# S5 chunk-state scan: the prompt sequence moved to the GPSIMD engine, with the latent sequence as one loop on the Vector engine

A Trainium2 kernel in raw Bass, reviewed for correctness before it was run.

## The reference

~~~python
import math, functools
import jax, jax.numpy as jnp
from jax import lax
import numpy as np
D_MODEL = 1024
BATCH = 1
SEQ = 128
DEPTH = 2
DEC_BATCH = 1
DEC_SEQ = 512
PAST_LEN = 128
GRID_W = 64
N_MIXERS = 2
N_ATTN_LAYERS = (DEPTH + 1) // 2
N_SSM_LAYERS = DEPTH // 2
N_HEADS = 16
N_KV_HEADS = 4
HEAD_DIM = 64
Q_WIDTH = N_HEADS * HEAD_DIM
KV_WIDTH = N_KV_HEADS * HEAD_DIM
WINDOW = 128
BLOCK = 128
ROPE_BASE = 10000.0
SSM_WIDTH = D_MODEL
SSM_GROUP = 16
N_GROUPS = SSM_WIDTH // SSM_GROUP
STATE = 64
SSM_CHUNK = 128
D_FF = -(-8 * D_MODEL // (3 * 256)) * 256
DN_ALPHA = (2 * DEPTH) ** 0.25
DN_BETA = (8 * DEPTH) ** -0.25
LN_EPS = 1e-5
NEG_INF = -1e30
kernel_name = "hybrid_swa_s5_diffusion_step"
def layer_norm(x, g, b):
    xf = x.astype(jnp.float32)
    mu = jnp.mean(xf, -1, keepdims=True)
    var = jnp.mean(jnp.square(xf - mu), -1, keepdims=True)
    return ((xf - mu) * lax.rsqrt(var + LN_EPS) * g + b).astype(x.dtype)
def ada_params(cvec, w, b):
    m = (jax.nn.silu(cvec) @ w + b).reshape(cvec.shape[0], 6, 1, D_MODEL)
    return [m[:, i] for i in range(6)]
def modulate(x, shift, scale):
    return x * (1 + scale) + shift
def swiglu(h, w1, w3, w2):
    return (jax.nn.silu(h @ w1) * (h @ w3)) @ w2
def trunk_layer(x, mods, mixer, ln_g, ln_b, w1, w3, w2):
    sh1, sc1, g1, sh2, sc2, g2 = mods
    out, extra = mixer(modulate(x, sh1, sc1))
    x = layer_norm(DN_ALPHA * x + g1 * out, ln_g[0], ln_b[0])
    x = layer_norm(DN_ALPHA * x + g2 * swiglu(modulate(x, sh2, sc2), w1, w3, w2), ln_g[1], ln_b[1])
    return x, extra
def split_qkv(h, w):
    n, t, _ = h.shape
    qkv = h @ w
    q = qkv[..., :Q_WIDTH].reshape(n, t, N_HEADS, HEAD_DIM)
    k = qkv[..., Q_WIDTH:Q_WIDTH + KV_WIDTH].reshape(n, t, N_KV_HEADS, HEAD_DIM)
    v = qkv[..., Q_WIDTH + KV_WIDTH:].reshape(n, t, N_KV_HEADS, HEAD_DIM)
    return q, k, v
def sink_softmax(s, sink):
    m = jnp.maximum(jnp.max(s, -1, keepdims=True), sink)
    p = jnp.exp(s - m)
    return p / (jnp.sum(p, -1, keepdims=True) + jnp.exp(sink - m))
def axial_rope_angles(t):
    n_rows = t // GRID_W
    row = jnp.repeat(jnp.arange(n_rows, dtype=jnp.float32), GRID_W)
    col = (jnp.arange(t) % GRID_W).astype(jnp.float32)
    nfreq = HEAD_DIM // 4
    inv = jnp.power(ROPE_BASE, -jnp.arange(nfreq, dtype=jnp.float32) / nfreq)
    return row[:, None] * inv, col[:, None] * inv
def rotate_half(x, ang):
    x1, x2 = jnp.split(x, 2, -1)
    c = jnp.cos(ang)[None, :, None, :].astype(x.dtype)
    s = jnp.sin(ang)[None, :, None, :].astype(x.dtype)
    return jnp.concatenate([x1 * c - x2 * s, x1 * s + x2 * c], -1)
def apply_axial_rope(x, ang_row, ang_col):
    xr, xc = jnp.split(x, 2, -1)
    return jnp.concatenate([rotate_half(xr, ang_row), rotate_half(xc, ang_col)], -1)
def context_attention(q, k, v, sink):
    n, L = q.shape[:2]
    g = N_HEADS // N_KV_HEADS
    qb = q.reshape(n, L // BLOCK, BLOCK, N_KV_HEADS, g, HEAD_DIM).swapaxes(0, 1)
    sink_b = sink.astype(jnp.float32).reshape(1, N_KV_HEADS, g, 1, 1)
    scale = HEAD_DIM ** -0.5
    def one_block(qj):
        s = jnp.einsum('nqkgd,nskd->nkgqs', qj, k, preferred_element_type=jnp.float32) * scale
        p = sink_softmax(s, sink_b).astype(v.dtype)
        return jnp.einsum('nkgqs,nskd->nqkgd', p, v)
    o = lax.map(one_block, qb)
    return o.swapaxes(0, 1).reshape(n, L, Q_WIDTH)
def latent_attention(q_rot, q_plain, k_rot, v, k_ctx, v_ctx, sink):
    n, t = q_rot.shape[:2]
    g = N_HEADS // N_KV_HEADS
    L = k_ctx.shape[1]
    kp = jnp.pad(k_rot, ((0, 0), (BLOCK, BLOCK), (0, 0), (0, 0)))
    vp = jnp.pad(v, ((0, 0), (BLOCK, BLOCK), (0, 0), (0, 0)))
    sink_b = sink.astype(jnp.float32).reshape(1, N_KV_HEADS, g, 1, 1)
    scale = HEAD_DIM ** -0.5
    q_offs = jnp.arange(BLOCK)
    k_offs = jnp.arange(3 * BLOCK) - BLOCK
    def one_block(j):
        start = j * BLOCK
        qr = lax.dynamic_slice_in_dim(q_rot, start, BLOCK, axis=1).reshape(n, BLOCK, N_KV_HEADS, g, HEAD_DIM)
        qp = lax.dynamic_slice_in_dim(q_plain, start, BLOCK, axis=1).reshape(n, BLOCK, N_KV_HEADS, g, HEAD_DIM)
        kj = lax.dynamic_slice_in_dim(kp, start, 3 * BLOCK, axis=1)
        vj = lax.dynamic_slice_in_dim(vp, start, 3 * BLOCK, axis=1)
        qpos = start + q_offs
        kpos = start + k_offs
        valid = (kpos[None, :] >= 0) & (kpos[None, :] < t) & (jnp.abs(qpos[:, None] - kpos[None, :]) <= WINDOW)
        s_loc = jnp.einsum('nqkgd,nskd->nkgqs', qr, kj, preferred_element_type=jnp.float32) * scale
        s_loc = jnp.where(valid, s_loc, NEG_INF)
        s_ctx = jnp.einsum('nqkgd,nskd->nkgqs', qp, k_ctx, preferred_element_type=jnp.float32) * scale
        p = sink_softmax(jnp.concatenate([s_ctx, s_loc], -1), sink_b).astype(v.dtype)
        return (jnp.einsum('nkgqs,nskd->nqkgd', p[..., :L], v_ctx)
                + jnp.einsum('nkgqs,nskd->nqkgd', p[..., L:], vj))
    o = lax.map(one_block, jnp.arange(t // BLOCK))
    return o.swapaxes(0, 1).reshape(n, t, Q_WIDTH)
def ctx_attn_mixer(h, w_qkv_a, w_o_a, sink_a):
    q, k, v = split_qkv(h, w_qkv_a)
    return context_attention(q, k, v, sink_a) @ w_o_a, (k, v)
def lat_attn_mixer(h, k_ctx, v_ctx, ang_row, ang_col, w_qkv_a, w_o_a, sink_a):
    q, k, v = split_qkv(h, w_qkv_a)
    o = latent_attention(apply_axial_rope(q, ang_row, ang_col), q,
                         apply_axial_rope(k, ang_row, ang_col), v, k_ctx, v_ctx, sink_a)
    return o @ w_o_a, None
def s5_discretise(lam_re, lam_im, log_dt, b_re, b_im):
    lam_re = lam_re.astype(jnp.float32)
    lam_im = lam_im.astype(jnp.float32)
    dt = jnp.exp(log_dt.astype(jnp.float32))[:, None]
    mag = jnp.exp(lam_re * dt)
    a_re = mag * jnp.cos(lam_im * dt)
    a_im = mag * jnp.sin(lam_im * dt)
    den = lam_re ** 2 + lam_im ** 2
    nr, ni = a_re - 1.0, a_im
    coef_re = ((nr * lam_re + ni * lam_im) / den)[..., None]
    coef_im = ((ni * lam_re - nr * lam_im) / den)[..., None]
    b_re = b_re.astype(jnp.float32)
    b_im = b_im.astype(jnp.float32)
    bb_re = coef_re * b_re - coef_im * b_im
    bb_im = coef_re * b_im + coef_im * b_re
    return a_re, a_im, bb_re, bb_im
def complex_linear_combine(e1, e2):
    a1r, a1i, b1r, b1i = e1
    a2r, a2i, b2r, b2i = e2
    return (a2r * a1r - a2i * a1i, a2r * a1i + a2i * a1r,
            a2r * b1r - a2i * b1i + b2r, a2r * b1i + a2i * b1r + b2i)
def s5_direction(u, h0_re, h0_im, lam_re, lam_im, log_dt, b_re, b_im, c_re, c_im, reverse):
    a_re, a_im, bb_re, bb_im = s5_discretise(lam_re, lam_im, log_dt, b_re, b_im)
    c_re = c_re.astype(jnp.float32)
    c_im = c_im.astype(jnp.float32)
    n, t = u.shape[:2]
    if reverse:
        u = jnp.flip(u, 1)
    uc = u.reshape(n, t // SSM_CHUNK, SSM_CHUNK, N_GROUPS, SSM_GROUP).swapaxes(0, 1)
    a_r = jnp.broadcast_to(a_re[None, None], (SSM_CHUNK, 1, N_GROUPS, STATE))
    a_i = jnp.broadcast_to(a_im[None, None], (SSM_CHUNK, 1, N_GROUPS, STATE))
    def chunk(carry, u_blk):
        hr, hi = carry
        bu_r = jnp.einsum('ncgm,gpm->cngp', u_blk, bb_re)
        bu_i = jnp.einsum('ncgm,gpm->cngp', u_blk, bb_im)
        bu_r = bu_r.at[0].add(a_re * hr - a_im * hi)
        bu_i = bu_i.at[0].add(a_re * hi + a_im * hr)
        _, _, sr, si = lax.associative_scan(complex_linear_combine, (a_r, a_i, bu_r, bu_i), axis=0)
        y = jnp.einsum('cngp,gmp->ncgm', sr, c_re) - jnp.einsum('cngp,gmp->ncgm', si, c_im)
        return (sr[-1], si[-1]), y
    (hr, hi), ys = lax.scan(chunk, (h0_re.astype(jnp.float32), h0_im.astype(jnp.float32)), uc)
    y = ys.swapaxes(0, 1).reshape(n, t, N_GROUPS, SSM_GROUP)
    if reverse:
        y = jnp.flip(y, 1)
    return y, hr, hi
def s5_mixer(h, h0_re, h0_im, w_in, lam_re, lam_im, log_dt, b_re, b_im, c_re, c_im, d_skip, w_glu, w_out):
    n, t, _ = h.shape
    u = (h @ w_in).astype(jnp.float32).reshape(n, t, N_GROUPS, SSM_GROUP)
    y_f, hfr, hfi = s5_direction(u, h0_re[:, 0], h0_im[:, 0], lam_re[0], lam_im[0], log_dt[0],
                                 b_re[0], b_im[0], c_re[0], c_im[0], False)
    y_b, hbr, hbi = s5_direction(u, h0_re[:, 1], h0_im[:, 1], lam_re[1], lam_im[1], log_dt[1],
                                 b_re[1], b_im[1], c_re[1], c_im[1], True)
    y = y_f + y_b + d_skip.astype(jnp.float32).reshape(N_GROUPS, SSM_GROUP) * u
    y = jax.nn.gelu(y.reshape(n, t, SSM_WIDTH)).astype(h.dtype)
    val, gate = jnp.split(y @ w_glu, 2, -1)
    out = (val * jax.nn.sigmoid(gate)) @ w_out
    return out, (jnp.stack([hfr, hbr], 1), jnp.stack([hfi, hbi], 1))
def setup_inputs(seed: int = 0) -> dict:
    key = jax.random.key(seed)
    ks = jax.random.split(key, 32)
    f32 = jnp.float32
    def nrm(k, shape, std):
        return std * jax.random.normal(k, shape, f32)
    n_idx = jnp.arange(STATE, dtype=f32)
    lam_shape = (N_SSM_LAYERS, 2, N_GROUPS, STATE)
    return {
        "x_prompt": nrm(ks[0], (BATCH, SEQ, D_MODEL), 1.0),
        "x_sample": nrm(ks[1], (DEC_BATCH, DEC_SEQ, D_MODEL), 1.0),
        "cache_k": nrm(ks[2], (DEC_BATCH, N_ATTN_LAYERS, PAST_LEN, N_KV_HEADS, HEAD_DIM), 1.0),
        "cache_v": nrm(ks[3], (DEC_BATCH, N_ATTN_LAYERS, PAST_LEN, N_KV_HEADS, HEAD_DIM), 1.0),
        "state_ssm_re": nrm(ks[4], (DEC_BATCH, N_SSM_LAYERS, 2, N_GROUPS, STATE), 0.3),
        "state_ssm_im": nrm(ks[5], (DEC_BATCH, N_SSM_LAYERS, 2, N_GROUPS, STATE), 0.3),
        "c": nrm(ks[6], (DEC_BATCH, D_MODEL), 1.0),
        "c_ctx": nrm(ks[7], (D_MODEL,), 1.0),
        "w_ada": nrm(ks[8], (DEPTH, D_MODEL, 6 * D_MODEL), 0.5 * D_MODEL ** -0.5),
        "b_ada": nrm(ks[9], (DEPTH, 6 * D_MODEL), 0.02),
        "ln_g": 1.0 + nrm(ks[10], (DEPTH, 2, D_MODEL), 0.02),
        "ln_b": nrm(ks[11], (DEPTH, 2, D_MODEL), 0.02),
        "w_qkv": nrm(ks[12], (N_ATTN_LAYERS, D_MODEL, Q_WIDTH + 2 * KV_WIDTH), D_MODEL ** -0.5),
        "w_o": nrm(ks[13], (N_ATTN_LAYERS, Q_WIDTH, D_MODEL), DN_BETA * Q_WIDTH ** -0.5),
        "attn_sink": nrm(ks[14], (N_ATTN_LAYERS, N_HEADS), 0.5),
        "ssm_w_in": nrm(ks[15], (N_SSM_LAYERS, D_MODEL, SSM_WIDTH), D_MODEL ** -0.5),
        "ssm_lam_re": -0.5 + nrm(ks[16], lam_shape, 0.01),
        "ssm_lam_im": math.pi * n_idx + nrm(ks[17], lam_shape, 0.01),
        "ssm_log_dt": jax.random.uniform(ks[18], (N_SSM_LAYERS, 2, N_GROUPS), f32,
                                         minval=math.log(1e-3), maxval=math.log(1e-1)),
        "ssm_b_re": nrm(ks[19], (N_SSM_LAYERS, 2, N_GROUPS, STATE, SSM_GROUP), (2 * SSM_GROUP) ** -0.5),
        "ssm_b_im": nrm(ks[20], (N_SSM_LAYERS, 2, N_GROUPS, STATE, SSM_GROUP), (2 * SSM_GROUP) ** -0.5),
        "ssm_c_re": nrm(ks[21], (N_SSM_LAYERS, 2, N_GROUPS, SSM_GROUP, STATE), STATE ** -0.5),
        "ssm_c_im": nrm(ks[22], (N_SSM_LAYERS, 2, N_GROUPS, SSM_GROUP, STATE), STATE ** -0.5),
        "ssm_d": nrm(ks[23], (N_SSM_LAYERS, SSM_WIDTH), 1.0),
        "ssm_w_glu": nrm(ks[24], (N_SSM_LAYERS, SSM_WIDTH, 2 * SSM_WIDTH), SSM_WIDTH ** -0.5),
        "ssm_w_out": nrm(ks[25], (N_SSM_LAYERS, SSM_WIDTH, D_MODEL), DN_BETA * SSM_WIDTH ** -0.5),
        "ffn_w1": nrm(ks[26], (DEPTH, D_MODEL, D_FF), D_MODEL ** -0.5),
        "ffn_w3": nrm(ks[27], (DEPTH, D_MODEL, D_FF), D_MODEL ** -0.5),
        "ffn_w2": nrm(ks[28], (DEPTH, D_FF, D_MODEL), DN_BETA * D_FF ** -0.5),
    }
def reference(x_prompt, x_sample, cache_k, cache_v, state_ssm_re, state_ssm_im, c, c_ctx,
              w_ada, b_ada, ln_g, ln_b, w_qkv, w_o, attn_sink,
              ssm_w_in, ssm_lam_re, ssm_lam_im, ssm_log_dt, ssm_b_re, ssm_b_im,
              ssm_c_re, ssm_c_im, ssm_d, ssm_w_glu, ssm_w_out,
              ffn_w1, ffn_w3, ffn_w2):
    def ssm_params(s):
        return (ssm_w_in[s], ssm_lam_re[s], ssm_lam_im[s], ssm_log_dt[s], ssm_b_re[s], ssm_b_im[s],
                ssm_c_re[s], ssm_c_im[s], ssm_d[s], ssm_w_glu[s], ssm_w_out[s])
    y = x_prompt
    zeros_state = jnp.zeros((x_prompt.shape[0], 2, N_GROUPS, STATE), jnp.float32)
    new_k, new_v, new_sr, new_si = [], [], [], []
    for l in range(DEPTH):
        mods = ada_params(c_ctx[None, :], w_ada[l], b_ada[l])
        if l % N_MIXERS == 0:
            a = l // N_MIXERS
            mixer = functools.partial(ctx_attn_mixer, w_qkv_a=w_qkv[a], w_o_a=w_o[a], sink_a=attn_sink[a])
        else:
            s = l // N_MIXERS
            mixer = functools.partial(s5_mixer, h0_re=zeros_state, h0_im=zeros_state,
                                      **dict(zip(('w_in', 'lam_re', 'lam_im', 'log_dt', 'b_re', 'b_im',
                                                  'c_re', 'c_im', 'd_skip', 'w_glu', 'w_out'), ssm_params(s))))
        y, extra = trunk_layer(y, mods, mixer, ln_g[l], ln_b[l], ffn_w1[l], ffn_w3[l], ffn_w2[l])
        if l % N_MIXERS == 0:
            new_k.append(extra[0])
            new_v.append(extra[1])
        else:
            new_sr.append(extra[0])
            new_si.append(extra[1])
    y_prompt = y
    z = x_sample
    ang_row, ang_col = axial_rope_angles(x_sample.shape[1])
    for l in range(DEPTH):
        mods = ada_params(c, w_ada[l], b_ada[l])
        if l % N_MIXERS == 0:
            a = l // N_MIXERS
            mixer = functools.partial(lat_attn_mixer, k_ctx=cache_k[:, a], v_ctx=cache_v[:, a],
                                      ang_row=ang_row, ang_col=ang_col,
                                      w_qkv_a=w_qkv[a], w_o_a=w_o[a], sink_a=attn_sink[a])
        else:
            s = l // N_MIXERS
            mixer = functools.partial(s5_mixer, h0_re=state_ssm_re[:, s], h0_im=state_ssm_im[:, s],
                                      **dict(zip(('w_in', 'lam_re', 'lam_im', 'log_dt', 'b_re', 'b_im',
                                                  'c_re', 'c_im', 'd_skip', 'w_glu', 'w_out'), ssm_params(s))))
        z, _ = trunk_layer(z, mods, mixer, ln_g[l], ln_b[l], ffn_w1[l], ffn_w3[l], ffn_w2[l])
    y_sample = z
    new_cache_k = jnp.stack(new_k, axis=1)
    new_cache_v = jnp.stack(new_v, axis=1)
    new_state_re = jnp.stack(new_sr, axis=1)
    new_state_im = jnp.stack(new_si, axis=1)
    return (y_prompt, y_sample, new_cache_k, new_cache_v, new_state_re, new_state_im)
_drawn_inputs = setup_inputs
def setup_inputs(seed=0):
    import zlib
    import numpy as np
    out = dict(_drawn_inputs(seed))
    spreads = {}
    factors = {'cache_k': 8.0,
     'cache_v': 8.0,
     'state_ssm_re': 7.498,
     'state_ssm_im': 7.562,
     'attn_sink': 45.435,
     'ssm_lam_re': 19.71,
     'ssm_c_re': 6.615,
     'ssm_c_im': 6.737}
    for name, (base, spread) in spreads.items():
        noise = np.random.default_rng([zlib.crc32(name.encode()), seed]).standard_normal(out[name].shape)
        drawn = base * np.exp(spread * noise) if base else spread * noise
        out[name] = __import__('jax').numpy.asarray(drawn.astype(out[name].dtype))
    for name, factor in factors.items():
        out[name] = (out[name] * factor).astype(out[name].dtype)
    return out
~~~

## The kernel before

This version passed the check below.

Parts that the change does not touch are left out, as marked.

~~~python
from contextlib import ExitStack, nullcontext
import numpy as np
import concourse.bass as bass
from concourse import mybir
ACT = mybir.ActivationFunctionType
ALU = mybir.AluOpType
F32 = mybir.dt.float32
F32R = mybir.dt.float32r
P = 128
D = 1024
KT = D // P
CTX = 128
LAT = 512
TOK = CTX + LAT
HALF = TOK // 2
FF = 2816
HEADS = 16
KV_HEADS = 4
HD = 64
GROUPS = 64
GCH = 16
STATE = 64
CHUNK = 8
NCHUNK = TOK // CHUNK
CCH = CTX // CHUNK
LCH = LAT // CHUNK
ALPHA = 4.0 ** 0.25
LN_EPS = 1e-5
SCALE = HD ** -0.5
NEG = -1e30
SLOTS = 4
MODQ = 6 * KT
QUAD = P // SLOTS
PHASES = [(0, 8), (8, 8), (16, 6)]
assert sum(_n for _, _n in PHASES) * P == FF
STAGES = [("qkv", 12), ("wo", 8)]
# ... lines 37 to 41 left out
BASE, COUNT = {}, {}
# ... lines 43 to 46 left out
PANELS = _at
ADA = 2 * MODQ
ADA_FIRST, ADA_SECOND = 2 * KT, MODQ + 2 * KT
ADA_SECOND_AT, ADA_THIRD_AT = BASE["wo"] + SLOTS, BASE["glu"] + SLOTS
ADA_APART = ADA_FIRST - SLOTS
# ... lines 52 to 58 left out
ITEMS = GROUPS // 4
ITEM_AT = {("up00", 3): 0, ("up00", 4): 1, ("up00", 5): 2, ("up00", 6): 3, ("down00", 0): 4,
           ("up01", 0): 5, ("up01", 2): 6, ("up01", 3): 7, ("up01", 4): 8, ("up01", 5): 9, ("up01", 6): 10,
           ("down01", 0): 11, ("up02", 0): 12, ("up02", 2): 13, ("up02", 3): 14, ("up02", 4): 15}
KERNELS_AFTER = {("up00", 2): 0, ("up00", 3): 1, ("up00", 4): 2, ("up00", 5): 3, ("up00", 6): 4, ("down00", 0): 5,
                 ("up01", 1): 6, ("up01", 2): 7, ("up01", 3): 8, ("up01", 4): 9, ("up01", 5): 10, ("up01", 6): 11,
                 ("down01", 0): 12, ("up02", 1): 13, ("up02", 2): 14, ("up02", 3): 15}
UNROLLED = ("up00", "up01", "up02", "down00", "down01")
SUMS_AFTER = {("up00", 4): 0, ("up00", 5): 1, ("up00", 6): 2, ("up00", 7): 3, ("down00", 0): 4, ("up01", 0): 5,
# ... lines 68 to 87 left out
class Chain:
# ... lines 89 to 96 left out
    def enter(self, i, per):
        self.i, self.per, self.start = i, per, self.n
    def leave(self, trips):
        assert self.n - self.start == self.per, (self.n - self.start, self.per)
        self.n, self.i = self.start + self.per * trips, None
def hybrid_step(nc, I, O):
    ctx = ExitStack()
    with ctx:
        def psum(name, shape):
            return ctx.enter_context(nc.psum_tensor(name, shape, F32))
        def sem(name):
            return ctx.enter_context(nc.semaphore(name))
        top = [((nc.sbuf_base + 63) // 64) * 64]
        def place(name, shape, dt=F32, at=None):
            size = int(np.prod(shape[1:])) * 4
            size = (size + 31) // 32 * 32
            where = top[0] if at is None else at
            t = nc.alloc_sbuf_tensor_at(name, shape, dt, offset=where)
            if at is None:
                top[0] += size
            return t, where + size
        def sb(name, shape, dt=F32):
            return place(name, shape, dt)[0]
        X = sb("X", [P, KT, TOK])
        RAW = sb("RAW", [P, SLOTS, KT, P])
        WH = sb("WH", [P, SLOTS, KT, P], F32R)
        WL = sb("WL", [P, SLOTS, KT, P], F32R)
        IDENT = sb("IDENT", [P, P])
        MEANW = sb("MEANW", [P, P])
        ONE = sb("ONE", [P, 2])
        PV1 = sb("PV1", [P, P])
        PV2 = sb("PV2", [P, 56])
        MODS = sb("MODS", [P, 2, MODQ, 2])
        SC = sb("SC", [P, KT, QUAD])
        SUMS = sb("SUMS", [P, GCH])
        FOLD = sb("FOLD", [P, KT, 2])
        NS = sb("NS", [P, 6, 5])
        rows_at = top[0]
        ROWS = sb("ROWS", [P, SLOTS * P])
        mt_at = top[0]
        MT = sb("MT", [P, 2, 2, P])
        XH = sb("XH", [P, KT, TOK], F32R)
        xl_at = top[0]
        XL = sb("XL", [P, KT, TOK], F32R)
        AR, AI = sb("AR", [P, 2, GROUPS]), sb("AI", [P, 2, GROUPS])
# ... lines 142 to 163 left out
        ADA_BUF = [RAW[:, :].rearrange("p u k m -> p u (k m)").rearrange("p u (k n) -> p u k n", k=2),
# ... lines 165 to 211 left out
        LAM_DMAS, SSM_DMAS = 6, 12
        ENT, e = place("ENT", [P, 2, GROUPS, NCHUNK], at=xh_at)
        U8, e = place("U8", [P, GROUPS, NCHUNK], at=common_end)
        ST, st_end = place("ST", [P, TOK // CHUNK + 2, 2, GROUPS], at=common_end + 4 * KT * TOK)
        UT, _e = place("UT", [P, KT, TOK], at=common_end + 4 * KT * TOK)
        YC, e = place("YC", [NCHUNK, 2, CHUNK, P], at=common_end + 4 * KT * TOK)
# ... lines 218 to 221 left out
        TOEP, e = place("TOEP", [P, 2, 8, P], at=e)
        SC1, e = place("SC1", [P, 2, 2, GROUPS], at=e)
        SC2, e = place("SC2", [P, 2, 2, GROUPS], at=e)
        FIN, e = place("FIN", [GROUPS, 2, P], at=e)
        assert e <= nc.sbuf_usable_end, (e, nc.sbuf_usable_end)
        B_SCR = nc.dram_tensor("b_scratch", (ITEMS, P, 8 * P), F32, kind="Internal").ap()
        C_SCR = nc.dram_tensor("c_scratch", (ITEMS, P, 8 * P), F32, kind="Internal").ap()
        M_SCR = nc.dram_tensor("m_scratch", (2, 2, SLOTS, MODQ * P), F32, kind="Internal").ap()
        K_SCR = nc.dram_tensor("k_scratch", (GROUPS, 2 * GCH, 15 * GCH), F32, kind="Internal").ap()
        U_SCR = nc.dram_tensor("u_scratch", (D, TOK), F32, kind="Internal").ap()
# ... lines 232 to 235 left out
        PS = psum("PS", [P, 8, 512])
        PSF = PS[:, :, :].rearrange("p b n -> p (b n)")
# ... lines 238 to 263 left out
        rows_read = sem("rows_read")
        rows_out = sem("rows_out")
        rows_t = sem("rows_t")
        mt_in = sem("mt_in")
        mods_ps = sem("mods_ps")
        mods_read = sem("mods_read")
        ada_done = sem("ada_done")
        x_t = sem("x_t")
        x_ready = sem("x_ready")
        xm_ready = sem("xm_ready")
        xh_ready = sem("xh_ready")
        xl_ready = sem("xl_ready")
        ln_sum, ln_mean, ln_cent = sem("ln_sum"), sem("ln_mean"), sem("ln_cent")
        ln_pivot, ln_s, ln_rs, ln_wide = sem("ln_pivot"), sem("ln_s"), sem("ln_rs"), sem("ln_wide")
        ln_m, ln_off, ln_var = sem("ln_m"), sem("ln_off"), sem("ln_var")
        ln_sq, ln_sqsum, ln_ms, ln_std = sem("ln_sq"), sem("ln_sqsum"), sem("ln_ms"), sem("ln_std")
        ln_y, ln_x = sem("ln_y"), sem("ln_x")
        out_t, out_a, out_v = sem("out_t"), sem("out_a"), sem("out_v")
        out_dma = sem("out_dma")
        kv_out = sem("kv_out")
        (att_t, att_kv, att_qrot, att_s, att_max, att_stat, att_exp, att_p, att_tr, att_pt,
         att_pv, att_oh, att_ol) = [sem("att_" + x) for x in (
             "t", "kv", "qrot", "s", "max", "stat", "exp", "p", "tr", "pt", "pv", "oh", "ol")]
        ATTN_DMAS = 5
        (lam_in, ssm_in, ssm_a, ssm_v, ssm_t, bb_ready, g_ready, kern_ps, ks_copied, ks_ready, bp_ready, bt_ps, bt_ready,
         inc_ps, inc_a, inc_v, scan_t, scan_done, ent_a, ent_v, y_ps, y_ready, yt_ps, fin_ps,
         fin_ready, fin_out, gelu_done, gelu_hi, gelu_lo) = [sem("s5_" + x) for x in (
             "lam_in", "in", "a", "v", "t", "bb", "g", "kern_ps", "ks_copied", "ks", "bp", "bt_ps", "bt",
             "inc_ps", "inc_a", "inc_v", "scan_t", "scan", "ent_a", "ent_v", "y_ps", "y", "yt_ps",
             "fin_ps", "fin", "fin_out", "gelu", "gelu_hi", "gelu_lo")]
        cp_out = [sem(f"s5_cp_out{u}") for u in range(2)]
        bt_out, ks_out = sem("s5_bt_out"), sem("s5_ks_out")
        u_out, u_in = [[sem(f"s5_u_{x}{half}") for half in range(2)] for x in ("out", "in")]
        bt_in = [sem(f"s5_bt_in{u}") for u in range(2)]
        cp_in = [sem(f"s5_cp_in{u}") for u in range(2)]
        pchain = Chain(nc.gpsimd, pool_chain)
        def loop(eng, trips):
            return eng.Fori(0, trips) if trips > 1 else nullcontext(0)
        def panel_parts(name, i, u):
            full = RAW[:, u, :, :]
            if name == "qkv":
                w = I["w_qkv"][0].rearrange("(k p) n -> p k n", p=P)
                if isinstance(i, int) and i == 2:
                    return [(full, w[:, :, D + P * u:D + P * u + P])]
                return [(RAW[:, u, :, HD * h:HD * h + HD], w[:, :, bass.ds(512 * i + 256 * h + HD * u, HD)])
                        for h in range(2)]
            if name == "wo":
                w = I["w_o"][0].rearrange("(b h j d) n -> b h d j n", b=2, h=2, j=4)
                return [(RAW[HD * h:HD * h + HD, u, 4 * b:4 * b + 4, :], w[b, h][:, :, bass.ds(512 * i + P * u, P)])
                        for b in range(2) for h in range(2)]
            if name.startswith("up"):
                layer, ph = int(name[2]), int(name[3])
                w = I["ffn_w1" if u % 2 == 0 else "ffn_w3"][layer].rearrange("(k p) n -> p k n", p=P)
                return [(full, w[:, :, bass.ds(PHASES[ph][0] * P + 256 * i + P * (u // 2), P)])]
            if name.startswith("down"):
                layer, ph = int(name[4]), int(name[5])
                f0, n = PHASES[ph]
                w = I["ffn_w2"][layer].rearrange("(k p) n -> p k n", p=P)
                return [(RAW[:, u, 0:n, :], w[:, f0:f0 + n, bass.ds(512 * i + P * u, P)])]
            if name == "glu":
                w = I["ssm_w_glu"][0].rearrange("(k p) (v c n) -> p k v c n", p=P, v=2, n=P)
                src = w[:, :, 1 - u % 2, bass.ds(2 * i + u // 2, 1), :]
                return [(full, src.rearrange("p k a n -> p k (a n)"))]
            w = I["ssm_w_in" if name == "win" else "ssm_w_out"][0].rearrange("(k p) n -> p k n", p=P)
            return [(full, w[:, :, bass.ds(512 * i + P * u, P)])]
        def load_turn(sp, name, i, first=False, after_ada=0):
            for u in range(SLOTS):
# ... lines 331 to 339 left out
        def load_stage(sp, name):
            with loop(sp, COUNT[name] // SLOTS) as i:
                load_turn(sp, name, i)
        def load_first_ada(sp):
# ... lines 344 to 348 left out
        def load_ada(sp, first, count, dense=None):
            layer, col = divmod(first, MODQ)
            w = I["w_ada"][layer].rearrange("(u k p) n -> u p k n", p=P, u=SLOTS)
            def body(i, peeled=False):
                for u in range(SLOTS):
                    if not peeled:
                        sp.wait_ge(ada_done, first + SLOTS * i + u - SLOTS + 1)
                    elif dense:
                        sp.wait_ge(hi_ready, dense - SLOTS + 1 + u)
                        sp.wait_ge(lo_ready, dense - SLOTS + 1 + u)
                    src = w[u][:, :, bass.ds(SLOTS * P * i + P * col, SLOTS * P)]
                    sp.dma_start(RAW[:, u].rearrange("p k m -> p (k m)").rearrange("p (k n) -> p k n", k=2), src
                                 ).then_inc(raw_in[u], 64)
            if dense is None:
                with sp.Fori(0, count // SLOTS) as i:
                    body(i)
            else:
                body(0, peeled=True)
                with sp.Fori(1, count // SLOTS) as i:
                    body(i)
        def split_hi(n, u, ada, first=False):
# ... lines 370 to 376 left out
        def stage_loop(eng, name, body):
            trips = COUNT[name] // SLOTS
            if name in UNROLLED:
                for i in range(trips):
                    body(i, False)
            elif BASE[name] + COUNT[name] == PANELS:
                with loop(eng, trips - 1) as i:
                    body(i, False)
                body(trips - 1, True)
            else:
                with loop(eng, trips) as i:
                    body(i, False)
        item_in = {}
        norm_after = [BASE["wo"] + 8, BASE["down02"] + 8, BASE["wout"] + 8, BASE["down12"] + 8]
        def pe_stage(pe, name, moving_h, moving_l, kt=KT, ready=None, count=0, paced=False):
# ... lines 392 to 459 left out
            else:
                with loop(pe, COUNT[name] // SLOTS - 1) as i:
                    turn(i)
        def pe_ada(pe, group, bank):
# ... lines 464 to 478 left out
        ADA_PARTS = [(0, 0, 2, 3, 0), (0, 2, 6, 7, 0), (1, 0, 2, 7, P), (1, 2, 6, 7, 0)]
        GROUPS_IN = [4, 12, 16, 24]
# ... lines 481 to 564 left out
        def act_gated(name, func):
            base = BASE[name]
            def body(i, last):
                for c in range(2):
                    n = base + SLOTS * i + 2 * c
# ... lines 570 to 580 left out
        def dve_gated(name, pairs_before):
            base = BASE[name]
            def body(i, last):
                for c in range(2):
                    n = base + SLOTS * i + 2 * c
# ... lines 586 to 603 left out
        def act_split_only(name):
            base = BASE[name]
            def body(i, last):
                for u in range(SLOTS):
                    if not last:
# ... lines 609 to 653 left out
        def dve_residual(name, layer, gate):
            base = BASE[name]
            v = nc.vector
            def body(i, last):
                for u in range(SLOTS):
                    n = base + SLOTS * i + u
# ... lines 660 to 677 left out
        def dve_residual_norm(name, layer, gate, q):
# ... lines 679 to 698 left out
            def add_square(k):
                v.wait_ge(ln_sq, KT * q + k + 1)
                v.wait_ge(ln_sqsum, 7 * q + k - 1) if 7 * q + k > 1 else None
                total = squares(q)[:, 2, :]
                v.tensor_tensor(total, total, squares(q)[:, k % 2, :], ALU.add).then_inc(ln_sqsum, 1)
            def split(u):
                if more:
# ... lines 706 to 746 left out
        def dve_store(name, dest):
            base = BASE[name]
            def body(i, last):
                for u in range(SLOTS):
                    n = base + SLOTS * i + u
# ... lines 752 to 757 left out
        def dve_mods(part):
# ... lines 759 to 769 left out
            v.tensor_tensor(MODS[:, layer, q], src, bias,
                            ALU.add).then_inc(mods_read, 1)
            v.wait_ge(mods_read, part + 1)
            for sixth in range(first, end):
# ... lines 774 to 785 left out
        def dve_norm(q):
# ... lines 787 to 796 left out
            v.scalar_tensor_tensor(out=s(2), in0=PS[:, bank + 1, 0:5], scalar=LN_EPS / ALPHA ** 2, in1=s(1),
                                   op0=ALU.add, op1=ALU.subtract).then_inc(ln_var, 1)
            v.wait_ge(ln_std, q + 1)
            v_link(v.reciprocal(s(3), s(4)))
# ... lines 801 to 921 left out
        STEPS = [(block, B, pair) for block in (None, 0, 1, 2, 3) for B in range(2) for pair in range(2)]
        HEADS_OF = [(j, h) for j in range(2) for h in range(2)]
        ADA_STEPS = list(range(4, 16))
# ... lines 925 to 957 left out
        SWAP_HALVES = [(p + 16) % 32 for p in range(32)]
# ... lines 959 to 1113 left out
        NB = GROUPS // 8
        FWD, BWD = slice(0, STATE), slice(STATE, P)
        def complex_mult(eng, chn, out_re, out_im, ar, ai, br, bi, t1, t2, minus_bi=None):
            chn.link(eng.tensor_tensor(t1, ar, br, ALU.mult))
            chn.link(eng.tensor_tensor(t2, ai, bi, ALU.mult))
# ... lines 1119 to 1122 left out
        def pool_ssm_start(g):
# ... lines 1124 to 1140 left out
            for s in range(4):
                src = I["ssm_d"][0:1, :].rearrange("a (b g n) -> a b g n", g=4, n=GCH)[:, :, s, :]
                g.dma_start(DB[32 * s:32 * s + GCH], src.to_broadcast([GCH, ITEMS, GCH])).then_inc(ssm_in, 16)
        TWO_PI = (6.28125, 0.0019350051879882812, 3.0199161e-07)
        ROUND = 12582912.0
# ... lines 1146 to 1171 left out
        def dve_discretise():
# ... lines 1173 to 1181 left out
            chn.link(ts(T1[:, :], ZI[:, :], 1.0 / (2 * np.pi), None, ALU.mult))
            chn.link(ts(T1[:, :], T1[:, :], ROUND, None, ALU.add))
            chn.link(ts(T1[:, :], T1[:, :], -ROUND, None, ALU.add))
            for part in TWO_PI:
                chn.link(v.scalar_tensor_tensor(out=ZI[:, :], in0=T1[:, :], scalar=-part, in1=ZI[:, :], op0=ALU.mult, op1=ALU.add))
            ts(ZI[:, :], ZI[:, :], 3.1415925, -3.1415925, ALU.min, ALU.max).then_inc(ssm_v, 1)
            v.wait_ge(ssm_a, 4)
            chn.link(tt(T1[:, :], SINH[:, :], SINH[:, :], ALU.mult))
            chn.link(ts(T1[:, :], T1[:, :], -2.0, 1.0, ALU.mult, ALU.add))
            gm = lambda r: GM[:, r].rearrange("g d p -> g (d p)")
            lam = lambda r: LAM[:, r].rearrange("g d p -> g (d p)")
            chn.link(tt(gm(0), MAG[:, :], T1[:, :], ALU.mult))
            chn.link(tt(gm(1), MAG[:, :], SIN[:, :], ALU.mult))
            chn.link(ts(T1[:, :], gm(0), -1.0, None, ALU.add))
            chn.link(tt(T2[:, :], lam(0), lam(0), ALU.mult))
            chn.link(tt(T3[:, :], lam(1), lam(1), ALU.mult))
            chn.link(tt(T2[:, :], T2[:, :], T3[:, :], ALU.add))
            chn.link(v.reciprocal(T2[:, :], T2[:, :]))
            chn.link(tt(gm(2), T1[:, :], lam(0), ALU.mult))
            chn.link(tt(T3[:, :], gm(1), lam(1), ALU.mult))
            chn.link(tt(gm(2), gm(2), T3[:, :], ALU.add))
            chn.link(tt(gm(2), gm(2), T2[:, :], ALU.mult))
            chn.link(tt(gm(3), gm(1), lam(0), ALU.mult))
# ... lines 1205 to 1207 left out
        def dve_powers():
# ... lines 1209 to 1214 left out
            for have in (1, 2, 4):
                pw = lambda r: POW[:, r, 1:have + 1, :]
                by = lambda r: POW[:, r, have:have + 1, :].to_broadcast([P, have, GROUPS])
                tmp = [PW1[:, 0:have * GROUPS].rearrange("p (k g) -> p k g", g=GROUPS),
                       PW2[:, 0:have * GROUPS].rearrange("p (k g) -> p k g", g=GROUPS)]
# ... lines 1220 to 1226 left out
            for r in range(2):
                chn.link(v.tensor_copy(AR[:, r, :], POW[:, 0, 8, :]))
            chn.link(v.tensor_copy(AI[:, 0, :], POW[:, 1, 8, :]))
            chn.link(ts(AI[:, 1, :], POW[:, 1, 8, :], -1.0, None, ALU.mult))
            v.tensor_copy(H0[:, :, :], AC[:, 4:6, :]).then_inc(ssm_v, 1)
            v.wait_ge(ssm_v, 5)
            v.wait_ge(ssm_in, 16 * SSM_DMAS)
            chn.link(v.tensor_tensor(DB[:, :, :], DB[:, :, :], SUMS[:, :].unsqueeze(1).to_broadcast([P, ITEMS, GCH]), ALU.mult))
        def pool_inputs(g):
            g.wait_ge(ssm_in, 16 * SSM_DMAS)
            g.wait_ge(ssm_a, 5)
            coef = [AC[:, 2 + r, :].unsqueeze(2).to_broadcast([P, GROUPS, GCH]) for r in range(2)]
            pchain.link(g.tensor_tensor(BW1[:, :, :], BB[:, 0], coef[1], ALU.mult))
            pchain.link(g.tensor_tensor(BW2[:, :, :], BB[:, 1], coef[1], ALU.mult))
            pchain.link(g.tensor_tensor(BB[:, 0], BB[:, 0], coef[0], ALU.mult))
            pchain.link(g.tensor_tensor(BB[:, 0], BB[:, 0], BW2[:, :, :], ALU.subtract))
            pchain.link(g.tensor_tensor(BB[:, 1], BB[:, 1], coef[0], ALU.mult))
            g.tensor_tensor(BB[:, 1], BB[:, 1], BW1[:, :, :], ALU.add).then_inc(bb_ready, 1)
            g.wait_ge(bb_ready, 1)
            g.wait_ge(ssm_a, 13)
# ... lines 1247 to 1263 left out
        def dve_kernels(b):
            v = nc.vector
            T, slot, half = b // 2, b % 2, slice(64 * (b % 2), 64 * (b % 2) + 64)
            c = [CT[:, r, T, half].rearrange("p (g n) -> p g n", n=GCH).unsqueeze(1).to_broadcast([P, 10, 4, GCH]) for r in range(2)]
            pw = [POWX[:, r, :, 4 * b:4 * b + 4].unsqueeze(3).to_broadcast([P, 10, 4, GCH]) for r in range(2)]
            out = [G[:, slot, r].rearrange("p g k n -> p k g n") for r in range(2)]
            part = W1[:, :, :, :].rearrange("p g k n -> p k g n")
# ... lines 1271 to 1284 left out
        def dve_sums(b):
            v = nc.vector
            v.wait_ge(ks_copied, 3 * b + 3)
            mid = KS[:, 7 * GCH:8 * GCH]
            v_link(v.tensor_tensor(mid, mid, KM[:, :], ALU.add))
            v.tensor_tensor(mid, mid, DB[:, b, :], ALU.add).then_inc(ks_ready, 1)
        def dve_after_pair(name, pair):
            if (name, pair) == ("up00", 0):
# ... lines 1293 to 1297 left out
        def pool_powers(g, b):
            if b:
                g.wait_ge(bt_out, 16 * b)
            bb = [BB[:, r, 4 * b:4 * b + 4, :].unsqueeze(1).to_broadcast([P, CHUNK, 4, GCH]) for r in range(2)]
            pw = [POWX[:, r, 8:0:-1, 4 * b:4 * b + 4].unsqueeze(3).to_broadcast([P, CHUNK, 4, GCH]) for r in range(2)]
            out = [BP[:, :, r, :].rearrange("p g (t m) -> p t g m", m=GCH) for r in range(2)]
            pchain.link(g.tensor_tensor(out[0], bb[0], pw[0], ALU.mult))
# ... lines 1305 to 1307 left out
            pchain.link(g.tensor_tensor(Q1[:, :, :, :], bb[1], pw[0], ALU.mult))
            g.tensor_tensor(out[1], out[1], Q1[:, :, :, :], ALU.add).then_inc(bp_ready, 1)
            g.wait_ge(bp_ready, b + 1)
        def pe_item(pe, b, bank):
# ... lines 1312 to 1355 left out
            after = {"up00": "down00", "up01": "down01"}
            if pair == COUNT[name] // 2 - 1 and name in after:
                act_item(ITEM_AT[after[name], 0], 4)
        def scan_views():
            return [(FWD, slice(0, CCH), slice(1, 1 + CCH)), (FWD, slice(CCH, NCHUNK), slice(CCH + 2, CCH + 2 + LCH)),
                    (BWD, slice(0, CCH), slice(CCH, 0, -1)), (BWD, slice(CCH, NCHUNK), slice(CCH + 1 + LCH, CCH + 1, -1))]
        def entering_views():
            return [(FWD, slice(0, CCH), slice(0, CCH)), (FWD, slice(CCH, NCHUNK), slice(CCH + 1, CCH + 1 + LCH)),
                    (BWD, slice(0, CCH), slice(CCH - 1, None, -1)), (BWD, slice(CCH, NCHUNK), slice(CCH + LCH, CCH, -1))]
        def load_u8(eng, half):
            eng.wait_ge(u_out[half], 16 * 4)
            gs = slice(32 * half, 32 * half + 32)
            for t in range(CHUNK):
                eng.dma_start(U8[GCH * t:GCH * t + GCH, gs, :], U_SCR.rearrange("(g c) n -> c g n", c=GCH)
                              [:, gs, NCHUNK * t:NCHUNK * t + NCHUNK]).then_inc(u_in[half], 16)
        def pool_ssm(g):
            def load_bt(T):
                g.dma_start(BT[:, T % 2].rearrange("p (b g) r n -> p b (g r n)", b=2),
                            B_SCR[2 * T:2 * T + 2].rearrange("b p n -> p b n")).then_inc(bt_in[T % 2], 16)
            g.wait_ge(xl_ready, 3 * KT)
            for T in range(2):
                load_bt(T)
            for m in range(KT):
                g.wait_ge(psum_free, BASE["win"] + m + 1)
                g.dma_start(U_SCR[P * m:P * m + P, :], UT[:, m, :]).then_inc(u_out[m // 4], 16)
                if m == 3:
                    load_u8(g, 0)
            for T in range(2, NB):
                g.wait_ge(inc_ps, T - 1)
                load_bt(T)
            pool_ada(3)
            g.wait_ge(fin_ready, 1)
            for r, nm in enumerate(("new_re", "new_im")):
                g.dma_start(O[nm][0, 0].rearrange("d g p -> g d p"), FIN[:, r, :].rearrange("g (d p) -> g d p", d=2)).then_inc(fin_out, 16)
        def load_outputs_matrices(sp):
            sp.wait_ge(inc_ps, NB)
            for T in range(NB):
                if T >= 2:
                    sp.wait_ge(y_ps, T - 1)
                sp.dma_start(CPL[:, T % 2].rearrange("p b r g n -> p b (r g n)"),
                             C_SCR[2 * T:2 * T + 2].rearrange("b p n -> p b n")).then_inc(cp_in[T % 2], 16)
                for t in range(CHUNK):
                    src = K_SCR[8 * T:8 * T + 8, 0:GCH].rearrange("g m n -> m g n")[:, :, GCH * (7 - t):GCH * (7 - t) + P]
                    sp.dma_start(TOEP[GCH * t:GCH * t + GCH, T % 2, :, :], src).then_inc(cp_in[T % 2], 16)
        def pe_ssm(pe):
            pe.wait_ge(psum_free, BASE["win"] + KT)
            for T in range(NB):
                pe.wait_ge(u_in[T // 4], 16 * CHUNK)
                pe.wait_ge(bt_in[T % 2], 16 * (T // 2 + 1))
                if T >= 2:
                    pe.wait_ge(inc_a, 2 * T - 2)
                    pe.wait_ge(inc_v, 2 * T - 2)
                for g in range(8):
                    for r in range(2):
                        c0 = 256 * (g % 2) + P * r
                        ins = nc.tensor.matmul(PS[:, 4 * (T % 2) + g // 2, c0:c0 + NCHUNK], BT[:, T % 2, g, r, :],
                                               U8[:, 8 * T + g, :], start=True, stop=True)
                ins.then_inc(inc_ps, 1)
            pe.wait_ge(inc_a, 2 * NB)
            pe.wait_ge(inc_v, 2 * NB)
            for group in range(GROUPS_IN[2], GROUPS_IN[3]):
                pe_ada(pe, group, 7)
            pe_mods(pe, 3)
            for T in range(NB + 1):
                if T < NB:
                    pe.wait_ge(cp_in[T % 2], 16 * 9 * (T // 2 + 1))
                    pe.wait_ge(ent_a, 2 * T + 2)
# ... lines 1423 to 1431 left out
                if T:
# ... lines 1433 to 1440 left out
                    ins.then_inc(yt_ps, 1)
            pe.wait_ge(y_ready, NB)
            for r in range(2):
                ins = nc.tensor.transpose(PS[0:GROUPS, 0, P * r:P * r + P], FINS[:, r, :], IDENT[:, :])
            ins.then_inc(fin_ps, 1)
        def scan_inputs(engine, T, parts, done):
            engine.wait_ge(inc_ps, T + 1)
            for rows, chunks, slots in parts:
                src = PS[rows, 4 * (T % 2):4 * (T % 2) + 4, :].rearrange("p b (g r c) -> p (b g) r c", g=2, r=2)[:, :, :, chunks]
                dst = ST[rows, slots, :, 8 * T:8 * T + 8].rearrange("p c r g -> p g r c")
                if engine is nc.scalar:
                    ins = engine.activation(dst, src, ACT.Copy)
# ... lines 1453 to 1455 left out
        def entering(engine, T, parts, done):
            for rows, chunks, slots in parts:
                src = ST[rows, slots, :, 8 * T:8 * T + 8].rearrange("p c r g -> p r g c")
                dst = ENT[rows, :, 8 * T:8 * T + 8, chunks]
                if engine is nc.scalar:
# ... lines 1461 to 1463 left out
                ins.then_inc(done, 1)
        def act_ssm():
            a = nc.scalar
            load_u8(a, 1)
            for T in range(NB):
                scan_inputs(a, T, scan_views()[0:2], inc_a)
            for group in range(GROUPS_IN[2], GROUPS_IN[3]):
                act_rows(group, 7)
            a.wait_ge(scan_done, 1)
            for T in range(NB):
                entering(a, T, entering_views()[0:2], ent_a)
            a.wait_ge(ent_a, 2 * NB)
            a.wait_ge(ent_v, 2 * NB)
            for T in range(NB + 1):
                if T < NB:
                    a.wait_ge(y_ps, T + 1)
                    if T >= 2:
                        a.wait_ge(yt_ps, T - 1)
                    a.activation(YC[:, T % 2].rearrange("c t (g n) -> c g t n", n=GCH),
                                 PSF[0:NCHUNK, 1024 * (T % 2):1024 * (T % 2) + 1024].rearrange("c (g t n) -> c g t n", g=8, n=GCH),
                                 ACT.Copy).then_inc(y_ready, 1)
                if T:
                    a.wait_ge(yt_ps, T)
                    a.activation(by_half(YIN[:, T - 1, :]), halves(4 + 2 * ((T - 1) % 2)), ACT.Gelu_apprx_tanh).then_inc(gelu_done, 1)
            a.wait_ge(fin_ps, 1)
            a.activation(FIN[:, :, :].rearrange("g r n -> g (r n)"), PS[0:GROUPS, 0, 0:2 * P], ACT.Copy).then_inc(fin_ready, 1)
            a.wait_ge(y_ps, NB)
            for m in range(KT):
                a.wait_ge(gelu_done, m + 1)
                a.activation(XH[:, m, :], YIN[:, m, :], ACT.Copy).then_inc(gelu_hi, 1)
        def dve_ssm():
            v = nc.vector
            v.wait_ge(u_out[0], 16 * 4)
            v.wait_ge(u_out[1], 16 * 4)
            v_link(v.memset(ST[:, 0, :, :], 0.0))
            v_link(v.tensor_copy(ST[:, CCH + 1, :, :], H0[:, :, :]))
            for T in range(NB):
                scan_inputs(v, T, scan_views()[2:4], inc_v)
            v.wait_ge(inc_a, 2 * NB)
            v.wait_ge(inc_v, 2 * NB)
            both = ST[:, 0:2 * (CCH + 1)].rearrange("p (a s) r g -> p a s (r g)", s=CCH + 1)
            def run(trips, first, n, count0):
                with loop(v, trips) as i:
                    for u in range(UN):
                        c = count0 + 4 * UN * i + 4 * u
                        s = first + UN * i + u
                        if n == 2:
                            last = both[:, :, bass.ds(s - 1, 1), :].rearrange("p a s (r g) -> p (a s) r g", r=2)
                            now = both[:, :, bass.ds(s, 1), :].rearrange("p a s (r g) -> p (a s) r g", r=2)
                        else:
                            last, now = ST[:, bass.ds(s - 1, 1)], ST[:, bass.ds(s, 1)]
                        shape = [P, n, 2, GROUPS]
                        ar = AR[:, :, :].unsqueeze(1).to_broadcast(shape)
                        ai = AI[:, :, :].unsqueeze(1).to_broadcast(shape)
                        t1, t2 = SC1[:, 0:n], SC2[:, 0:n]
                        v.tensor_tensor(t1, last, ar, ALU.mult).then_inc(scan_t, 1)
                        v.tensor_tensor(t2[:, :, ::-1, :], last, ai, ALU.mult).then_inc(scan_t, 1)
                        v.wait_ge(scan_t, c + 1)
                        v.tensor_tensor(now, now, t1, ALU.add).then_inc(scan_t, 1)
                        v.wait_ge(scan_t, c + 3)
                        v.tensor_tensor(now, now, t2, ALU.add).then_inc(scan_t, 1)
                        v.wait_ge(scan_t, c + 4)
                return count0 + 4 * UN * trips
            UN = 16
            c = run(CCH // UN, 1, 2, 0)
            run((LCH - CCH) // UN, 2 * CCH + 2, 1, c)
            v.tensor_copy(FINS[:, :, :], ST[:, CCH, :, :]).then_inc(scan_done, 1)
            for T in range(NB):
                entering(v, T, entering_views()[2:4], ent_v)
            dve_mods(3)
            for m in range(KT):
                v.wait_ge(gelu_hi, m + 1)
                v.tensor_tensor(XL[:, m, :], YIN[:, m, :], XH[:, m, :].bitcast(F32), ALU.subtract).then_inc(gelu_lo, 1)
        def XBANK(k):
            return 4 + 2 * (k % 2)
        def dve_out(v):
            v.wait_ge(ln_rs, 4)
            v.wait_ge(gains_in, 32)
            v_link(v.tensor_scalar(NS[:, 3, :], NS[:, 3, :], -0.5, None, ALU.mult))
            for b in range(5):
                v.wait_ge(out_t, b + 1)
                at = 1024 * (b % 4)
                v.scalar_tensor_tensor(out=OUTN[:, b, :], in0=PSF[:, at:at + D], scalar=NS[:, 0, b:b + 1], in1=GAIN[:, :],
                                       op0=ALU.subtract, op1=ALU.mult).then_inc(out_a, 1)
                v.wait_ge(out_a, b + 1)
                v.scalar_tensor_tensor(out=OUTN[:, b, :], in0=OUTN[:, b, :], scalar=NS[:, 3, b:b + 1], in1=OFFSET[:, :],
                                       op0=ALU.mult, op1=ALU.add).then_inc(out_v, 1)
        def out_pieces(b):
            pieces, i = [], P * b
            while i < P * b + P:
                t, c = divmod(i, NCHUNK)
                stop = min(P * b + P, i - c + (CCH if c < CCH else NCHUNK))
                dst, c0 = (O["y_prompt"], c) if c < CCH else (O["y_sample"], c - CCH)
                pieces.append((slice(i - P * b, stop - P * b),
                               dst[0].rearrange("(c t) n -> t c n", t=CHUNK)[t, c0:c0 + stop - i, :]))
                i = stop
# ... lines 1560 to 1588 left out
        def _(sp):
# ... lines 1590 to 1595 left out
            for t, r, src in rows:
                sp.dma_start(SV[r:r + src.shape[0], t, :], src).then_inc(small_in, 16)
            sp.dma_start(IDENT[:, :], I["k_ident"]).then_inc(const_in, 16)
            load_first_ada(sp)
# ... lines 1600 to 1619 left out
        def _(a):
# ... lines 1621 to 1642 left out
            a.dma_start(CV[:, :], I["cache_v"][0, 0].rearrange("s h d -> s (h d)")).then_inc(attn_in, 16)
            a.dma_start(SINK[:, :], I["attn_sink"][0:1, :].to_broadcast([P, HEADS])).then_inc(sink_in, 16)
            act_split_only("qkv")
            act_attention_start()
# ... lines 1647 to 1666 left out
            act_split_norm("down12", 3)
            last = 3
            act_norm(last)
            store_tokens(a, 1)
        @block.vector
        def _(v):
# ... lines 1673 to 1676 left out
            v.tensor_reduce(SUMS[:, :], IDENT[:, :].rearrange("p (u s) -> p s u", u=SLOTS)[:, 0:GCH, :],
                            mybir.AxisListType.X, ALU.add).then_inc(sums_ready, 1)
            v.wait_ge(pv_ready, 2)
            gains = PV1[:, 2 * MODQ:2 * MODQ + 4 * KT]
# ... lines 1681 to 1714 left out
            dve_residual_norm("down12", 1, 5, 3)
            last = 3
            dve_norm(last)
            dve_out(v)
        @block.gpsimd
        def _(g):
# ... lines 1721 to 1731 left out
            g.wait_ge(psum_free, BASE["wout"] + 8)
            g.dma_start(GAIN[:, :], I["ln_g"].rearrange("l i n -> (l i) n")[3:4, :].to_broadcast([P, D])).then_inc(gains_in, 16)
            g.dma_start(OFFSET[:, :], I["ln_b"].rearrange("l i n -> (l i) n")[3:4, :].to_broadcast([P, D])).then_inc(gains_in, 16)
        @block.tensor
        def _(pe):
# ... lines 1737 to 1772 left out
OUTPUTS = {"y_prompt": (1, CTX, D), "y_sample": (1, LAT, D), "new_k": (1, 1, CTX, KV_HEADS, HD),
           "new_v": (1, 1, CTX, KV_HEADS, HD), "new_re": (1, 1, 2, GROUPS, STATE), "new_im": (1, 1, 2, GROUPS, STATE)}
def kernel(**inputs):
# ... lines 1776 to 1780 left out
    handles = {n: nc.dram_tensor("in_" + n, a.shape, mybir.dt.from_np(a.dtype), kind="ExternalInput").ap()
               for n, a in arrays.items()}
    outs = {n: nc.dram_tensor("out_" + n, s, F32, kind="ExternalOutput").ap() for n, s in OUTPUTS.items()}
# ... lines 1784 to 1787 left out
~~~

## The change

The prompt and latent scans over chunk states are independent, and the Vector engine used to run the prompt's 16 steps side by side with the first 16 latent steps in double-width instructions. This version gives the prompt scan to the otherwise idle GPSIMD engine, which works in the second half of the `SC1`/`SC2` scratch and counts its instructions on a new semaphore `scan_p`. The Vector engine then runs all 64 latent steps as one loop of four trips of 16. It waits for the prompt scan before copying the final prompt state and extracting the entering states.

~~~diff
--- before.py
+++ after.py
@@ -290,8 +290,9 @@
          fin_ready, fin_out, gelu_done, gelu_hi, gelu_lo) = [sem("s5_" + x) for x in (
              "lam_in", "in", "a", "v", "t", "bb", "g", "kern_ps", "ks_copied", "ks", "bp", "bt_ps", "bt",
              "inc_ps", "inc_a", "inc_v", "scan_t", "scan", "ent_a", "ent_v", "y_ps", "y", "yt_ps",
              "fin_ps", "fin", "fin_out", "gelu", "gelu_hi", "gelu_lo")]
+        scan_p = sem("s5_scan_p")
         cp_out = [sem(f"s5_cp_out{u}") for u in range(2)]
         bt_out, ks_out = sem("s5_bt_out"), sem("s5_ks_out")
         u_out, u_in = [[sem(f"s5_u_{x}{half}") for half in range(2)] for x in ("out", "in")]
         bt_in = [sem(f"s5_bt_in{u}") for u in range(2)]
@@ -1382,8 +1383,9 @@
                     load_u8(g, 0)
             for T in range(2, NB):
                 g.wait_ge(inc_ps, T - 1)
                 load_bt(T)
+            pool_scan_prompt(g)
             pool_ada(3)
             g.wait_ge(fin_ready, 1)
             for r, nm in enumerate(("new_re", "new_im")):
                 g.dma_start(O[nm][0, 0].rearrange("d g p -> g d p"), FIN[:, r, :].rearrange("g (d p) -> g d p", d=2)).then_inc(fin_out, 16)
@@ -1490,8 +1492,22 @@
             a.wait_ge(y_ps, NB)
             for m in range(KT):
                 a.wait_ge(gelu_done, m + 1)
                 a.activation(XH[:, m, :], YIN[:, m, :], ACT.Copy).then_inc(gelu_hi, 1)
+        UN = 16
+        def pool_scan_prompt(g):
+            g.wait_ge(inc_a, 2 * NB)
+            g.wait_ge(inc_v, 2 * NB)
+            for s in range(1, CCH + 1):
+                c = 4 * (s - 1)
+                t1, t2 = SC1[:, 1], SC2[:, 1]
+                g.tensor_tensor(t1, ST[:, s - 1], AR[:, :, :], ALU.mult).then_inc(scan_p, 1)
+                g.tensor_tensor(t2[:, ::-1, :], ST[:, s - 1], AI[:, :, :], ALU.mult).then_inc(scan_p, 1)
+                g.wait_ge(scan_p, c + 1)
+                g.tensor_tensor(ST[:, s], ST[:, s], t1, ALU.add).then_inc(scan_p, 1)
+                g.wait_ge(scan_p, c + 3)
+                g.tensor_tensor(ST[:, s], ST[:, s], t2, ALU.add).then_inc(scan_p, 1)
+                g.wait_ge(scan_p, c + 4)
         def dve_ssm():
             v = nc.vector
             v.wait_ge(u_out[0], 16 * 4)
             v.wait_ge(u_out[1], 16 * 4)
@@ -1500,34 +1516,25 @@
             for T in range(NB):
                 scan_inputs(v, T, scan_views()[2:4], inc_v)
             v.wait_ge(inc_a, 2 * NB)
             v.wait_ge(inc_v, 2 * NB)
-            both = ST[:, 0:2 * (CCH + 1)].rearrange("p (a s) r g -> p a s (r g)", s=CCH + 1)
-            def run(trips, first, n, count0):
-                with loop(v, trips) as i:
-                    for u in range(UN):
-                        c = count0 + 4 * UN * i + 4 * u
-                        s = first + UN * i + u
-                        if n == 2:
-                            last = both[:, :, bass.ds(s - 1, 1), :].rearrange("p a s (r g) -> p (a s) r g", r=2)
-                            now = both[:, :, bass.ds(s, 1), :].rearrange("p a s (r g) -> p (a s) r g", r=2)
-                        else:
-                            last, now = ST[:, bass.ds(s - 1, 1)], ST[:, bass.ds(s, 1)]
-                        shape = [P, n, 2, GROUPS]
-                        ar = AR[:, :, :].unsqueeze(1).to_broadcast(shape)
-                        ai = AI[:, :, :].unsqueeze(1).to_broadcast(shape)
-                        t1, t2 = SC1[:, 0:n], SC2[:, 0:n]
-                        v.tensor_tensor(t1, last, ar, ALU.mult).then_inc(scan_t, 1)
-                        v.tensor_tensor(t2[:, :, ::-1, :], last, ai, ALU.mult).then_inc(scan_t, 1)
-                        v.wait_ge(scan_t, c + 1)
-                        v.tensor_tensor(now, now, t1, ALU.add).then_inc(scan_t, 1)
-                        v.wait_ge(scan_t, c + 3)
-                        v.tensor_tensor(now, now, t2, ALU.add).then_inc(scan_t, 1)
-                        v.wait_ge(scan_t, c + 4)
-                return count0 + 4 * UN * trips
-            UN = 16
-            c = run(CCH // UN, 1, 2, 0)
-            run((LCH - CCH) // UN, 2 * CCH + 2, 1, c)
+            with loop(v, LCH // UN) as i:
+                for u in range(UN):
+                    c = 4 * UN * i + 4 * u
+                    s = CCH + 2 + UN * i + u
+                    last, now = ST[:, bass.ds(s - 1, 1)], ST[:, bass.ds(s, 1)]
+                    shape = [P, 1, 2, GROUPS]
+                    ar = AR[:, :, :].unsqueeze(1).to_broadcast(shape)
+                    ai = AI[:, :, :].unsqueeze(1).to_broadcast(shape)
+                    t1, t2 = SC1[:, 0:1], SC2[:, 0:1]
+                    v.tensor_tensor(t1, last, ar, ALU.mult).then_inc(scan_t, 1)
+                    v.tensor_tensor(t2[:, :, ::-1, :], last, ai, ALU.mult).then_inc(scan_t, 1)
+                    v.wait_ge(scan_t, c + 1)
+                    v.tensor_tensor(now, now, t1, ALU.add).then_inc(scan_t, 1)
+                    v.wait_ge(scan_t, c + 3)
+                    v.tensor_tensor(now, now, t2, ALU.add).then_inc(scan_t, 1)
+                    v.wait_ge(scan_t, c + 4)
+            v.wait_ge(scan_p, 4 * CCH)
             v.tensor_copy(FINS[:, :, :], ST[:, CCH, :, :]).then_inc(scan_done, 1)
             for T in range(NB):
                 entering(v, T, entering_views()[2:4], ent_v)
             dve_mods(3)
~~~

## The check

The check is the build for the chip, then a run in the instruction-level simulator with its race detector on. The run must end, and the outputs must be finite and agree with the reference within bounds. The ways it can end:

A. it passes
B. a data race: two accesses to the same memory (SBUF, PSUM or DRAM) that nothing orders, a PSUM bank conflict among them
C. a semaphore race: a wait that different increments can meet, or an increment or clear that is not ordered with a wait and can change what the wait sees
D. deadlock or hang: instructions wait on each other for ever, whether the build finds the cycle, the simulator stops, or the run times out
E. NaN or inf turns up in an output or on the way
F. wrong values: finite, but they differ from the reference by more than the check allows
G. a read of memory that was never written or still holds another tile's data, or an access out of bounds
H. the build refuses the kernel: no space, an operand or instruction that the hardware rules do not allow, or a check of the builder such as low-precision accumulation
I. the chip stops the program with an error

## The review, before the run

**Ordering into the GPSIMD scan.** It reads `ST[:, 0]` (Vector memset), slots 1..16 (ScalarE forward rows, Vector backward rows), `AR` and `AI`.
- It opens with `g.wait_ge(inc_a, 2 * NB)` and `g.wait_ge(inc_v, 2 * NB)`. Each `scan_inputs` call adds one per part, two parts per T, so 16 means every input write has landed.
- The memset goes through `v_link` and the `AR`/`AI` writes through chain links, all on Vector before its `inc_v` increments. The `inc_v` wait therefore covers them.
- `UT` shares the start of `ST`. Vector waits for both `u_out` semaphores before writing `ST`, so the same wait covers `UT`.

**Ordering inside the GPSIMD scan.** Each step adds 4 to `scan_p`.
- The two multiplies write different scratch and read only `ST[:, s - 1]`, `AR` and `AI`.
- The first add waits for c+1 (t1 written). The second waits for c+3 (t2 and the first add). The next step waits for c+4, which protects both the new state and scratch reuse.
- By the Trainium skill's GPSIMD Engine Reference, consecutive Pool instructions do not synchronise the cores with each other. Every read-after-write here has a semaphore wait.
- At c+1 two increments are in flight. They come from one in-order engine, and the Vector scan that passed uses the same pattern. This spot deserves the least trust, because no visible older GPSIMD code waits this way.

**Concurrent access.** GPSIMD touches slots 0..16, `SC1[:, 1]` and `SC2[:, 1]`. Vector touches slots 17..81, `SC1[:, 0:1]` and `SC2[:, 0:1]`. These are disjoint bytes. The reversed view `t2[:, ::-1, :]` stays inside its own half. `AR` and `AI` are only read. Vector's register-held slots resolve to 17 and up. `SC1`/`SC2` follow `TOEP` in sequential placement, so SP's `TOEP` and `CPL` loads miss them, as before.

**Ordering out.** 16 steps × 4 = 64 = `4 * CCH`, which Vector awaits before `FINS` is copied from slot 16. That copy raises `scan_done`, which ScalarE awaits before `entering`. Vector's own `entering` follows in program order. `YC` overlays slots 0..15, but ScalarE writes it only after `ent_a` and `ent_v` reach 16, so after every GPSIMD access.

**Vector loop.** `LCH // UN` = 4 trips. s runs from 18 to 18 + 48 + 15 = 81, the last of 82 slots. The first `last` is slot 17, which holds `H0`. c runs 0..252 in fours, each trip adds 64, and the total is 256 as before. The one-wide slices match the old n = 1 branch.

**Deadlock.** GPSIMD now reaches `pool_ada(3)` later, so ScalarE's `act_rows` and the PE's `pe_mods(3)` may wait longer.
- The prompt scan needs only `inc_a` and `inc_v`. ScalarE finishes its `inc_a` work before `act_rows`, and Vector finishes its `inc_v` work before its loop.
- `inc_ps` 8 needs the `BT` loads, which GPSIMD issues before the scan.
- Vector's wait for `scan_p` precedes `dve_mods(3)`, and nothing in the prompt scan depends on that. No cycle.

**Build.** `UN` moves to the enclosing scope and its local assignment is gone. `pool_scan_prompt` is defined after `pool_ssm` but resolved when the engine block calls it. All operands are SBUF fp32 `[P, 2, GROUPS]`. A negative step as a GPSIMD input already exists (`8:0:-1` in `pool_powers`); here it is an output. The visible semaphores number about 90, and one more should fit in the 256 on the core, of which some are reserved.

**Numerics.** `AI` holds +a_im and −a_im, so the reversed write gives t2[1] = hr·a_im and t2[0] = −hi·a_im, as before. Products and order of adds are unchanged.

Chances: A 88, B 4, C 3, D 1, E 0.5, F 1, G 0.5, H 1.5, I 0.5.
Forecast: A.

## The result

The version passed the check. It also gave the right result on a Trainium2 chip.

## Which parts matter

Each of these was run through the same check:

- the change without its part at lines 1504 to 1529 (from `both = ST[:, 0:2 * (CCH + 1)].rearrange("p (a s) r g -> p a s (r g)", `) of the kernel before: failed with a data race ("RaceCondition: Single-core race (core 0) / WRITE(SC1_140) without proper synchronization with prior op WRITE(SC1_140) which is DVE instruction #1045, but this WRITE is only synchronized with DVE instructions through #1044. / Prior Instruction I-4994 : DVE TensorTensor wait:S[s5_inc_v]>=16 out=[dt.float32@SC1_140_set:[[256, 128], [1, 256]]] in=[dt.float32@ST_133_set:[[10496, 128], [2176, 2], [1, 128]], dt.float32@AR_67_set:[[128, 128], [0, 2], [1, 128]]] op=AluOpType.mult  update:S[s5_scan_t]++1")

## Why

The change holds because neither scan writes bytes that the other touches while they run side by side (both read `AR` and `AI`), and semaphores order both ends of the GPSIMD scan.

**Scratch.** `SC1` and `SC2` are `[P, 2, 2, GROUPS]`, so each half is 128 fp32 per partition. GPSIMD uses `SC1[:, 1], SC2[:, 1]`, elements 128 to 255. Vector now uses `SC1[:, 0:1], SC2[:, 0:1]`, elements 0 to 127.

The run that kept the old Vector scan decides that this narrowing is needed. There the Vector multiply writes `SC1` with the pattern `[[256, 128], [1, 256]]`, which is both halves. The detector reports a write to `SC1` that nothing orders with it.

The message fits the semaphores. The later write is synchronized with Vector only through #1044, and #1045 is the multiply that waits for `s5_inc_v` to reach 16. The wait `g.wait_ge(inc_v, 2 * NB)` covers Vector's work up to its input copies and nothing after them. That the later writer is GPSIMD is inferred; the message names only the earlier instruction.

**State slots.** The same message shows the old input as `[2176, 2]`: a step of 17 slots of 128, so slots 0 and 17 together. In the new code GPSIMD reads slots 0 to 16 and writes slots 1 to 16. Vector starts at s = 18 with `last` in slot 17, which holds `H0`, and ends at 18 + 48 + 15 = 81, the last of the 82 slots. Had the latent loop begun at `CCH + 1`, its first `last` would be slot 16, which GPSIMD writes, and it would add into the initial state (not run).

**Into the scan.** Each of the 8 values of T adds two to `inc_a` and two to `inc_v`, so both waits for 16 cover every input copy. The memset of slot 0 and the writes of `AR` and `AI` come earlier on Vector, through its chained links. Waiting on `inc_a` alone would leave the backward rows of T = 6 and 7 unordered (not run); those of smaller T are covered through the PE's waits on `inc_v`.

**Inside the scan.** Each step adds 4 to `scan_p`. The first add waits for c + 1, the second for c + 3, and the next step for c + 4. Leaving out the last wait would leave the next step's read of the state and its overwrite of `SC2[:, 1]` ordered by no semaphore (not run). The GPSIMD Engine Reference of the Trainium skill says that consecutive Pool instructions are no barrier between the Q7 cores. Here all operands span the same partitions, so each core reads back only its own share, and the waits are present as well.

**Out of the scan.** 16 steps of 4 give 64, which is `v.wait_ge(scan_p, 4 * CCH)`. It stands before the copy of slot 16 into `FINS` and before Vector's `entering` calls. That copy raises `scan_done`, on which ScalarE waits before its own `entering`, so ScalarE is covered through Vector. Without the wait, both engines could read prompt slots still being summed (not run).

**No cycle.** In GPSIMD's order the prompt scan comes after the `load_bt` loop and before `pool_ada(3)`. From other engines it waits only for input copies that ScalarE and Vector make before their own later waits. Vector waits for `scan_p` after its latent loop, and GPSIMD needs nothing from beyond that point to finish the scan. The wait for `fin_ready` comes after the scan on GPSIMD.

**Numbers.** `scan_t` still ends at 4 trips × 16 steps × 4 = 256, as 64 + 192 did before. Products and order of adds are unchanged.

The left-out run replaced the whole Vector scan and stopped at its first race. It therefore does not show separately whether the slots, the `scan_p` wait or the double addition into prompt slots would each have failed.

## On a chip

The chip gave the right result, but no timing is shown, so the gain is open. By the SBUF page of the Trainium skill, a Vector instruction with two SBUF inputs contends with a GPSIMD instruction that reads SBUF, and every `tensor_tensor` of the scan on Vector is of that kind, so the two scans may block each other in part.

## The review in hindsight

The forecast was right. The deciding step was the paragraph on concurrent access: "GPSIMD touches slots 0..16, `SC1[:, 1]` and `SC2[:, 1]`. Vector touches slots 17..81, `SC1[:, 0:1]` and `SC2[:, 0:1]`. These are disjoint bytes." The run with the old Vector scan failed on `SC1`, part of the scratch named there, so the result depends on that point.

The count of 64 against `4 * CCH`, and the route through `scan_done` to ScalarE, closed the other end.

The review put its least trust in the wait for c + 1 with two increments in flight. The run shows that place accepted. The closer call was the width of the Vector scratch slice: old code of width two in `SC1` races with a later write to `SC1`, by inference GPSIMD's.

The review missed no fault.

## What to carry to other kernels

When part of a loop moves to another engine, check that the engine left behind has stopped touching the moved part's scratch as well as its data: the race reported in the run above was on a scratch write still two wide. A wait on a producer's semaphore orders at most the work up to that increment, so whatever the producer does afterwards needs an ordering of its own wherever it writes bytes that the other engine uses or reads bytes that the other engine writes. Count the new semaphore's total against the one wait that hands the result back, and check that this wait stands before the first reader on every engine.
